# A change to a kernel

A Trainium2 kernel in Tile. Each change is traced through the code before it is run; then its result is given, and at the end why.

## The inputs

From the reference program:

~~~python
D_MODEL = 1024
BATCH = 1
SEQ = 512
DEPTH = 2
N_MIXERS = 4
HEAD_DIM = 64
ROPE_THETA = 500000.0
ROT_DIM = HEAD_DIM // 4
Q_BLOCK = 128
A_HEADS = 16
A_KV_HEADS = 4
A_WINDOW = 128
B_HEADS = 16
B_Q_RANK = 384
B_KV_RANK = 256
B_NOPE = 64
B_ROPE = 32
B_V = 64
C_HEADS = 16
C_KV_HEADS = 4
C_CMP_LEN = 32
C_CMP_STRIDE = 16
C_CMP_HIDDEN = 128
C_SEL_LEN = 64
C_N_SEL = 16
C_WINDOW = 512
D_HEADS = 8
D_SUB = 64
M_GROUPS = 4
M_PER_GROUP = 8
M_EXPERTS = M_GROUPS * M_PER_GROUP
M_TOPK = 2
M_HIDDEN = 512
LN_EPS = 1e-5
RMS_EPS = 1e-6
D_MIX = D_MODEL
N_GROUPS = 4
GROUP_WIDTH = D_MIX // N_GROUPS
N_HEADS_GROUP = GROUP_WIDTH // HEAD_DIM
CONF_KERNEL = 31
SHORT_KERNEL = 3
FFN_KERNEL = 3
D_FF = 2816
BLOCK_Q = 128
RET_CHUNK = 128
ROPE_BASE = 10000.0
NORM_EPS = 1e-6
N_IN_SLICES = 12
D_IN = N_IN_SLICES * GROUP_WIDTH
_drawn_inputs = setup_inputs
def setup_inputs(seed=0):
    out = dict(first_inputs(seed))
    for name, value in second_inputs(seed + 1).items():
        if name != "x":
            out[name + "_2"] = value
    return out
def setup_inputs(seed=0):
    import zlib
    import numpy as np
    out = dict(_drawn_inputs(seed))
    spreads = {}
    factors = {'b_q_norm': 7.01, 'b_kv_norm': 3.987, 'conf_dw_b_2': 2.848, 'conf_ln_b_2': 5.999}
    for name, (base, spread) in spreads.items():
        noise = np.random.default_rng([zlib.crc32(name.encode()), seed]).standard_normal(out[name].shape)
        drawn = base * np.exp(spread * noise) if base else spread * noise
        out[name] = jnp.asarray(drawn.astype(out[name].dtype))
    for name, factor in factors.items():
        out[name] = (out[name] * factor).astype(out[name].dtype)
    return out
~~~

## The kernel

This version passes the check below. Parts that the changes do not touch are left out, as marked.

~~~python
import math
from contextlib import ExitStack
import numpy as np
import concourse.bass as bass
import concourse.tile as tile
from concourse import mybir
from concourse.bass import ds
F32 = mybir.dt.float32
F32R = mybir.dt.float32r
BF16 = mybir.dt.bfloat16
I32 = mybir.dt.int32
U32 = mybir.dt.uint32
# ... lines 13 to 16 left out
T = 512
D = 1024
NT = 4
BIG = 1.0e30
LOW = -3.0e38
ALPHA = (2 * 2) ** 0.25
LN_EPS = 1e-5
# ... lines 24 to 38 stand in the diff
    pos = np.arange(T, dtype=f)
    def rope_table(inv):
        ang = (pos[:, None] * inv[None, :].astype(f)).astype(f).astype(np.float64)
# ... lines 42 to 61 left out
    c["t_iota"] = np.broadcast_to(np.arange(1, CAP + 1, dtype=f), (128, CAP)).copy()
    c["t_desc"] = np.broadcast_to(np.arange(8, 0, -1, dtype=f), (128, 8)).copy()
# ... lines 64 to 70 left out
    for h in range(4):
        lg = math.log1p(-2.0 ** (-5.0 - h))
        dec.append(np.where(x >= 0, np.exp(np.maximum(x, 0) * lg) * 0.125, 0.0))
    c["t_decay"] = np.stack(dec).astype(f)
    return c
class XT:
    def __init__(self, b, n):
        self.tiles = []
        self.grow(b, n)
    def grow(self, b, n):
        for i in range(0, n, 2):
            if n - i >= 2:
                self.tiles.append((b.bt([128, 2, T], F32R, "xh"), b.bt([128, 2, T], F32R, "xl")))
            else:
                t = b.bt([128, 2, T], F32R, "xhl")
                self.tiles.append((t[:, 0:1], t[:, 1:2]))
    def pair(self, k):
        return self.tiles[k // 2]
# ... lines 89 to 94 stand in the diff
        nc = self.nc
        pool = lambda n, **k: ctx.enter_context(tc.tile_pool(name=n, bufs=1, **k))
        self.cst = pool("cst")
        self.bigp = pool("bigp")
        self.wtp = pool("wtp")
        self.smp = pool("smp")
# ... lines 101 to 107 stand in the diff
        self.mhalf = self.cst.tile([128, 1], F32, name="mhalf")
        self.junk = self.cst.tile([128, 512], BF16, name="junk")
        nc.vector.memset(self.mhalf, -0.5)
        self.tq, self.pre_q, self.deferred = [], iter(()), []
        self.bg = iter(())
# ... lines 113 to 123 left out
    def nm(self, p):
        self.n += 1
        return f"{p}{self.n}"
    def bt(self, shape, dt=F32, name="b"):
        self.live += 1
        assert self.live <= NB, "big slots"
        return self.bigp.tile(shape, dt, name=self.nm(name), tag="big", bufs=NB)
    def free(self, n=1):
        self.live -= n
        assert self.live >= 0
        self.pump()
    def wt(self, shape, dt=F32, name="w"):
        return self.wtp.tile(shape, dt, name=self.nm(name), tag="wt", bufs=NWT)
    def sm(self, cols, name="s"):
        if cols <= 16:
            return self.smp.tile([128, cols], F32, name=self.nm(name), tag="sm", bufs=32)
        return self.smp.tile([128, cols], F32, name=self.nm(name), tag="sml", bufs=5)
    def ps(self, shape, name="p", dt=F32):
        return self.psp.tile(shape, dt, name=self.nm(name), tag="ps", bufs=8)
    def push(self, specs, cap):
        self.queue.extend((sp, cap) for sp in specs)
        self.pump()
    def recap(self, cap):
        self.queue = [(sp, cap) for sp, _ in self.queue]
        self.pump()
    def pump(self):
# ... lines 150 to 156 stand in the diff
            self.stream += cost
            st = self.bigp.tile(shape, F32, name=self.nm("st"), tag="big", bufs=NB)
            for dst, src in parts:
                self.nc.sync.dma_start(dst(st), src)
            self.ready.append([st, split, cost, 0])
    def split(self, e, eng=None):
        nc = self.nc
        assert self.live < NB, "big slots"
        st, _, _, _ = e
        shape = list(st.shape)
        hi = self.bigp.tile(shape, F32R, name=self.nm("hi"), tag="big", bufs=NB)
        lo = self.bigp.tile(shape, F32R, name=self.nm("lo"), tag="big", bufs=NB)
# ... lines 169 to 171 left out
    def part(self, name):
        self.prep_as = PREP[name]
        self.recap(self.prep_as[3])
    def prep(self, n=None, age=None, look=None):
        d = self.prep_as
        n, age, look = (d[i] if x is None else x for i, x in enumerate((n, age, look)))
        for e in self.ready[:look]:
            if n and e[1] and e[3] >= age:
                self.split(e)
                n -= 1
            e[3] += 1
    def take(self):
        assert self.ready, (self.live, self.stream)
        if self.ready[0][1]:
            self.split(self.ready[0], self.nc.vector)
        t, _, cost, _ = self.ready.pop(0)
        self.taken.append(cost)
        return t
    def done(self):
        n = sum(self.taken)
        self.taken = []
        self.stream -= n
        self.free(n)
# ... lines 195 to 205 left out
    def tm_block(self, xT, order, consume, n=512, lag=None, late=False, hooks={}):
# ... lines 207 to 210 left out
        for t in range(NT):
            s = slice(t * 128, (t + 1) * 128)
# ... lines 213 to 215 left out
            for i, k in enumerate(order):
# ... lines 217 to 231 left out
    def tm_block_k(self, xT, order, consume, n=512, pre=None):
        pp = [self.ps([128, 512])[:, :n] for _ in range(NT)]
        for i, k in enumerate(order):
            if i % 2 == 0:
                hi, lo = self.take()
            for t in range(NT):
                if pre and i == 0:
                    pre(t)
                s = slice(t * 128, (t + 1) * 128)
# ... lines 241 to 257 left out
    def split_to(self, *parts):
        for hi, _, src in parts:
            self.nc.scalar.activation(hi, src, AF.Copy)
        for hi, lo, src in parts:
            self.nc.vector.tensor_tensor(out=lo, in0=src, in1=hi.bitcast(F32), op=ALU.subtract)
# ... lines 263 to 269 left out
    def brow(self, *vs):
        t = self.bt([128, D], F32, "gb")
# ... lines 272 to 279 left out
    def ln_chunk(self, c, gb, between=None, st=None):
# ... lines 281 to 292 left out
        for s in (slice(0, 512), slice(512, 1024)):
            nc.vector.scalar_tensor_tensor(h[:, s], h[:, s], r, gb[1][:, s], op0=ALU.mult, op1=ALU.add)
    def rstd2(self, ss, eps):
# ... lines 296 to 298 left out
        nc.gpsimd.tensor_scalar(r, r, 1.0 / D, eps, op0=ALU.mult, op1=ALU.add)
        nc.gpsimd.tensor_tensor(r, r, self.mhalf, op=ALU.pow)
        return r
    def ln_parts(self, c, gb, su):
        nc = self.nc
        h = [self.h[c][:, q * 512:(q + 1) * 512] for q in range(2)]
        nm, v = self.sm(1), self.sm(2)
        nc.vector.tensor_scalar(nm, su[:, 0:1], su[:, 1:2], -1.0 / D, op0=ALU.add, op1=ALU.mult)
        for q in range(2):
            nc.scalar.activation(self.junk, h[q], AF.Square, bias=nm, accum_out=v[:, q:q + 1])
# ... lines 309 to 311 left out
        for q in range(2):
            nc.vector.scalar_tensor_tensor(x[q], h[q], nm, gb[0][:, q * 512:(q + 1) * 512], op0=ALU.add, op1=ALU.mult)
# ... lines 314 to 317 left out
    def t_chunk(self, srcs, c):
        nc = self.nc
        if self.xT is None:
            self.xT = XT(self, 8)
        xT = self.xT
        s = slice(c * 128, (c + 1) * 128)
        for j in range(2):
# ... lines 325 to 327 left out
            self.split_to(*((*(x[:, :, s] for x in xT.pair(4 * j + k)), p[:, k:k + 2]) for k in (0, 2)))
    def later(self, c, fn):
        self.tq.append((c, fn))
# ... lines 331 to 349 left out
        for _ in range(n):
# ... lines 351 to 353 left out
        for _ in range(n):
# ... lines 355 to 366 left out
    def specs_a(self):
# ... lines 368 to 371 left out
        for half in range(2):
            for gp in range(2):
                v = wo[gp * 512:(gp + 1) * 512, half * 512:(half + 1) * 512].rearrange("(q f d) c -> q d f c", q=2, f=4)
                for f in (0, 2):
                    o.append(([((lambda t, q=q: t[q * 64:(q + 1) * 64]), v[q][:, f:f + 2]) for q in range(2)], [128, 2, 512], True))
        return s, o
    def layer_a(self):
        nc, I = self.nc, self.I
# ... lines 380 to 383 left out
        self.push(s[:1], 20)
        for c in range(1, NT):
            nc.sync.dma_start(self.h[c], x[c * 128:(c + 1) * 128])
        self.push(s[1:4], 20)
# ... lines 388 to 390 left out
        self.push(s[4:], 16)
# ... lines 392 to 395 left out
        self.push(o, 12)
        xT = self.xT = XT(self, 8)
        kv = [self.bt([128, 2, 512], F32, "kv") for _ in range(2)]
        qq = [[self.bt([128, 2, 512], F32, "q") for _ in range(2)] for _ in range(2)]
        def eat(dst, nh):
            def f(t, p):
                d = dst[t // 2][:, t % 2]
                nc.scalar.copy(d, p)
# ... lines 404 to 409 left out
        self.split(self.ready[0], nc.vector)
# ... lines 411 to 413 left out
        for _ in self.tm_block_k(xT, k8, eat(kv, 4), pre=lambda t: arrive(t) if t >= AS else None):
# ... lines 415 to 418 left out
        kd = [self.bt([128, 2, 4, 2, 64], F32, "kd") for _ in range(2)]
# ... lines 420 to 423 left out
        kTs = [self.bt([128, 2, T], F32, "kT") for _ in range(2)]
        kT = [kTs[g // 2][:, g % 2] for g in range(4)]
        qT = []
        def tr_q(q):
            qTs = [self.bt([128, 2, T], F32, "qT") for _ in range(2)]
            qT.extend(qTs[j // 2][:, j % 2] for j in range(4))
            for j in range(4):
# ... lines 431 to 433 left out
                (nc.vector.tensor_copy if j % 2 else nc.scalar.copy)(qT[4 * q + j], p)
        def tr_k(g):
# ... lines 436 to 438 left out
            (nc.vector.tensor_copy if g % 2 else nc.scalar.copy)(kT[g], p)
# ... lines 440 to 443 left out
        for _ in q0:
            pass
        q1 = self.tm_block(xT, k8, eat(qq[1], 8))
# ... lines 447 to 453 stand in the diff
            return 256 if u % 4 else 128
        def S_(u, mid=None):
# ... lines 456 to 459 left out
            bs = slice(b * 128, (b + 1) * 128)
            mx, nm, es, sums = self.sm(8), self.sm(8), self.sm(8), self.sm(8)
            hs = slice(8 * q, 8 * q + 8)
            P[u] = {}
            for g in range(2):
                pe = [self.ps([128, 2, 256]) for _ in range(2)]
                for m in range(2):
                    for i in range(2):
                        r = slice(i * 64, (i + 1) * 64)
                        nc.tensor.matmul(pe[i][:, m, :wd], qT[4 * q + 2 * g + m][r, bs], kT[2 * q + g][r, kb0:kb0 + wd], start=True, stop=True)
# ... lines 470 to 478 left out
            nc.vector.scalar_tensor_tensor(nm, mx, scale, sink[:, hs], op0=ALU.mult, op1=ALU.max)
            nc.vector.tensor_tensor(out=es, in0=sink[:, hs], in1=nm, op=ALU.subtract)
            nc.vector.tensor_scalar(nm, nm, -1.0, None, op0=ALU.mult)
            st[u] = nm, es, sums
        def E_(u, i):
            nm, es, sums = st[u]
            for h in range(4 * i, 4 * i + 4):
                x = P[u][h]
                nc.scalar.activation(x, x, AF.Exp, bias=nm[:, h:h + 1], scale=scale, accum_out=sums[:, h:h + 1])
            if i:
                nc.scalar.activation(es, es, AF.Exp)
        def N_(u):
            nm, es, sums = st.pop(u)
# ... lines 492 to 501 left out
        def PT_(u):
            PT[u] = []
            nkb = width(u) // 128
            for gi in range(2):
                for kb in range(nkb):
                    pt = self.ps([128, 4, 128])
                    for hh in range(4):
                        nc.tensor.transpose(pt[:, hh], P[u][4 * gi + hh][:, kb * 128:(kb + 1) * 128], self.ident)
                    y = self.wt([128, 4, 128], F32, "PT")
                    (nc.vector.tensor_copy if kb else nc.scalar.copy)(y, pt)
                    PT[u].append(y)
            del P[u]
        def PV_(u):
            q, b = u // 4, u % 4
            nkb = width(u) // 128
            po = self.ps([128, 4, 128])
            for kb in range(nkb):
                tb = b + 1 - nkb + kb
                for gi in range(2):
                    g = 2 * q + gi
                    nc.tensor.matmul(po[gi * 64:(gi + 1) * 64], kv[tb // 2][:, tb % 2, 256 + g * 64:320 + g * 64], PT[u][gi * nkb + kb],
                                     start=(kb == 0), stop=(kb == nkb - 1))
            del PT[u]
            out[u] = po
# ... lines 526 to 533 stand in the diff
        next(q1)
        N_(0)
        S_(1)
        E_(1, 0)
        def attend():
# ... lines 539 to 545 stand in the diff
                    E_(u + 1, 1)
                if u < 6:
                    S_(u + 2, lambda: N_(u + 1))
# ... lines 549 to 554 left out
                if u == 1:
                    for _ in q1:
                        pass
                    self.free(8)
                    self.part("a")
                yield
                PV_(u)
                if u < 6:
                    E_(u + 2, 0)
# ... lines 564 to 570 stand in the diff
        def eat(half):
            def f(t, p):
                hc = self.h[t][:, half * 512:(half + 1) * 512]
                nc.vector.scalar_tensor_tensor(hc, hc, ALPHA, p, op0=ALU.mult, op1=ALU.add)
# ... lines 575 to 580 stand in the diff
        k8 = list(range(8))
        main = self.tm_block_k(oT, k8, eat(0))
        for i, _ in enumerate(side):
            for _ in range(at.get(i, 0)):
                next(main)
        for _ in main:
            pass
        self.free(nfree)
        self.recap(NB)
        for _ in self.tm_block(oT, k8, eat(1), hooks=self.hooks):
            pass
        self.free(2)
    def specs_moe(self, l):
        g, u, d = self.I["moe_w_gate"][l], self.I["moe_w_up"][l], self.I["moe_w_down"][l]
        s = []
        for p in range(NE // 2):
            for w in (g, u):
                for k in (0, 2, 4, 6):
                    for e in (2 * p, 2 * p + 1):
                        s.append(([(lambda t: t, w[e].rearrange("(p k) c -> p k c", k=8)[:, k:k + 2])], [128, 2, 512], False))
            for k in range(4):
                for e in (2 * p, 2 * p + 1):
                    s.append(([(lambda t: t, d[e].rearrange("(p k) c -> p k c", k=4)[:, k:k + 1])], [128, 1, 1024], False))
# ... lines 604 to 611 stand in the diff
        nc.sync.dma_start(self.wr[:, :, 4:36], I["moe_w_expert"][l].rearrange("(k p) c -> p k c", p=128))
        t = lambda n, *sh: self.rt.tile([128, NT, *sh], F32, name=self.nm(n), tag=n)
        self.rg = {n: t(n, w) for n, w in (("gl", 4), ("gy", 4), ("es", 8), ("m8", 8), ("ee", 16), ("top", 2), ("sel", 32), ("R", 32))}
        self.R = self.rg["R"]
        self.st0 = {"P": self.wt([128, NT, 2 * CAP], F32R, "P"), "px": [self.ps([128, 64, 8]) for _ in range(2)]}
        self.xr, self.pl = {}, {}
    def moe_x(self, c):
        nc = self.nc
        xs = self.xr[c] = []
        for j in range(2):
# ... lines 622 to 626 left out
            nc.scalar.copy(x, p)
            xs.append(x)
    def moe_logits(self, c):
# ... lines 630 to 636 left out
        nc.scalar.copy(lt, p)
# ... lines 638 to 640 left out
    def moe_route(self, c):
# ... lines 642 to 657 left out
        nc.scalar.copy(g["gl"][:, c], pl[:, 0:4])
# ... lines 659 to 662 left out
        ix = self.rt.tile([128, 8], U32, name=self.nm("ix"), tag="ix", bufs=4)
# ... lines 664 to 676 left out
    def moe_rank(self, c):
# ... lines 678 to 686 left out
        nc.vector.scalar_tensor_tensor(self.R[:, c:c + 2], pr, 1.0, sel[:, c:c + 2], op0=ALU.add, op1=ALU.mult)
        yield
        sh = [128, 2, 2, CAP]
        nc.vector.tensor_tensor(out=self.st0["P"][:, c:c + 2].rearrange("p c (e j) -> p c e j", e=2),
                                in0=self.R[:, c:c + 2, 0:2, None].to_broadcast(sh),
                                in1=self.iota[:, None, None, :].to_broadcast(sh), op=ALU.is_equal)
# ... lines 693 to 698 stand in the diff
        n = int(np.prod(shape[1:]))
        t = self.rt.tile([128, n], F32, name=self.nm("r"), tag="rs" if n <= 32 else "rb", bufs=5 if n <= 32 else 1)
        if len(shape) == 3:
            return t.rearrange("p (a b) -> p a b", a=shape[1])
        return t.rearrange("p (a b c) -> p a b c", a=shape[1], b=shape[2])
    def moe_weights(self):
# ... lines 705 to 730 left out
        Wt = self.rt.tile([128, NT, 32, 3], BF16, name=self.nm("Wt"), tag="Wt")
        for i in range(3):
            nc.vector.tensor_copy(Wt[:, :, :, i], w)
            if i < 2:
                nc.vector.tensor_tensor(out=w, in0=w, in1=Wt[:, :, :, i], op=ALU.subtract)
        self.Wt = Wt
    def moe_onehot(self, st):
        nc = self.nc
        P = st["P"] = self.wt([128, NT, 2 * CAP], F32R, "P")
        sh = [128, NT, 2, CAP]
        nc.vector.tensor_tensor(out=P.rearrange("p c (e j) -> p c e j", e=2), in0=st["R"][:, :, :, None].to_broadcast(sh),
# ... lines 742 to 746 left out
    def moe_pick(self, st, c, j):
        for n, src in enumerate((self.hh, self.hl)):
            self.nc.tensor.matmul(st["px"][j], st["P"][:, c], src[c][:, j * 512:(j + 1) * 512],
# ... lines 750 to 756 stand in the diff
            (nc.vector.tensor_copy if j else nc.scalar.copy)(o, i)
    def moe_gather(self, st):
# ... lines 759 to 764 left out
    def moe_back(self, st):
# ... lines 766 to 768 left out
        for c in range(NT):
            nc.tensor.matmul(pw, P16[:, c], st["W"][:, c], start=(c == 0), stop=(c == NT - 1))
        ws = self.sm(1)
        for e in range(2):
            r = slice(e * 64, (e + 1) * 64)
# ... lines 774 to 777 left out
        C = self.wt([128, NT, 128], F32R, "C")
        nc.scalar.copy(C, pc)
# ... lines 780 to 793 stand in the diff
        for k in range(0, 8, 2):
            we = [take(), take()]
            for kk in (k, k + 1):
                for e in range(2):
                    r = slice(e * 64, (e + 1) * 64)
                    nc.tensor.matmul(p[r], st["xT"][kk // 4][:, kk % 4, r], we[e][:, kk - k], start=(kk == 0), stop=(kk == 7))
# ... lines 800 to 810 left out
    def moe_hT(self, st):
# ... lines 812 to 816 left out
        nc.scalar.copy(st["hT"], p)
    def moe_down(self, st, take):
        nc = self.nc
        pd = [self.ps([128, 512]) for _ in range(2)]
        for k in range(4):
            we = [take(), take()]
            for j in range(2):
                for e in range(2):
                    r = slice(e * 64, (e + 1) * 64)
# ... lines 826 to 828 left out
        for j in range(2):
# ... lines 830 to 832 left out
            st["y"].append((yh, yl))
    def moe_combine(self, st, first, last=None):
# ... lines 835 to 850 left out
    def moe_start(self):
        nc, st = self.nc, self.st0
# ... lines 853 to 867 left out
        for c, (parts, shape, _) in enumerate(self.hs):
# ... lines 869 to 895 left out
    def moe_main(self, l, before, last):
        nc = self.nc
        np_ = NE // 2
        self.moe_start()
# ... lines 900 to 910 stand in the diff
            else:
                self.free(8)
                before()
            self.moe_gate(st, self.take)
# ... lines 915 to 921 stand in the diff
                self.moe_gather(nx)
# ... lines 923 to 930 stand in the diff
                    nc.gpsimd.tensor_tensor(out=self.h[c], in0=self.hh[c].bitcast(F32), in1=self.hl[c].bitcast(F32), op=ALU.add)
        self.moe_combine(sts[-1], False, last)
    def moe_most(self):
        nc = self.nc
        m = self.sm(1)
        nc.vector.tensor_reduce(m, self.R.rearrange("p c e -> p (c e)"), axis=AX, op=ALU.max)
        p = self.ps([128, 128])
        nc.tensor.transpose(p[:1], m, self.ident)
        self.most = self.rt.tile([1, 1], I32, name=self.nm("mi"), tag="mi")
        nc.vector.tensor_reduce(self.most, p[:1], axis=AX, op=ALU.max)
    def moe_overflow(self, l):
        nc, tc, I = self.nc, self.tc, self.I
        x = self.bigp.tile([128, 1024], F32, name=self.nm("Rx"), tag="big", bufs=NB)
        R = x[:, 0:128].rearrange("p (c e) -> p c e", c=NT)
        Wt, wx = (x[:, i:i + 192].bitcast(BF16).rearrange("p (c e k) -> p c e k", c=NT, k=3) for i in (128, 320))
        most = nc.values_load(self.most[0:1, 0:1], min_val=0, max_val=T)
        with tc.If(most > CAP):
            nc.vector.tensor_copy(R, self.R)
            nc.vector.tensor_copy(Wt, self.Wt)
            with tc.For_i(0, (T - 1) // CAP, 1):
                nc.vector.tensor_scalar(R, R, float(-CAP), None, op0=ALU.add)
                with tc.For_i(0, NE // 2, 1) as p:
                    def dyn():
# ... lines 954 to 958 left out
                        v = I["moe_w_down"][l].rearrange("(a two) (p k) c -> a two p k c", two=2, k=4)
                        for k in range(4):
# ... lines 961 to 974 stand in the diff
                    self.moe_gate(st, take)
                    self.moe_up(st, take)
# ... lines 977 to 980 left out
                    nc.vector.tensor_copy(tmp[:, :, 0:30], R[:, :, 2:32])
                    nc.vector.tensor_copy(tmp[:, :, 30:32], R[:, :, 0:2])
                    nc.vector.tensor_copy(R, tmp)
                    nc.vector.tensor_copy(wx[:, :, 0:30], Wt[:, :, 2:32])
                    nc.vector.tensor_copy(wx[:, :, 30:32], Wt[:, :, 0:2])
                    nc.vector.tensor_copy(Wt, wx)
    def specs_b(self):
        I = self.I
# ... lines 989 to 991 left out
        for i in range(4):
# ... lines 993 to 996 left out
            g.append((parts, [128, 2, 2, 4, 64], True))
        o = self.spec_tm(I["b_w_o"][0], 0) + self.spec_tm(I["b_w_o"][0], 512)
        return a, g, o
    def start_b(self):
        nc, I = self.nc, self.I
# ... lines 1002 to 1005 left out
        cq, ckv = XT(self, 3), XT(self, 2)
# ... lines 1007 to 1013 left out
        def down(t):
            self.flush(t)
            s = slice(t * 128, (t + 1) * 128)
# ... lines 1017 to 1021 left out
            for b in (1, 0) if t else (0, 1):
# ... lines 1023 to 1027 left out
                if b:
                    nc.scalar.copy(c1[:, :128], pp[1][:, :128])
# ... lines 1030 to 1043 left out
            def rest():
# ... lines 1045 to 1050 left out
                self.split_to(*((*(y[:, :, s] for y in x.pair(k)), src)
# ... lines 1052 to 1054 left out
        for t in range(NT):
            rest.append(down(t))
# ... lines 1057 to 1061 left out
        self.free(8)
        self.b0 = rt, cq, ckv, pkr, rest[3]
    def layer_b(self):
        nc, I = self.nc, self.I
        for _ in self.down:
# ... lines 1067 to 1072 left out
        ring = [self.bt([128, 2, T], F32, "kr") for _ in range(2)]
        def q_step(g, t, ws):
            if t == 0:
                Q[g] = [self.bt([128, 2, 2, 192], F32, "q") for _ in range(2)]
                ws += [self.take(), self.take()]
            s = slice(t * 128, (t + 1) * 128)
# ... lines 1079 to 1086 left out
            nc.scalar.copy(d.rearrange("p j (x d) -> p j x d", d=64)[:, :, 0:3:2],
# ... lines 1088 to 1097 left out
        def k_step(u, ws):
            if u % 2 == 0:
                ws.append(self.take())
# ... lines 1101 to 1108 left out
        def v_step(g, t, ws):
            hi, lo = ws[0]
            if t == 0:
                V[g] = self.bt([128, NT, 4, 64], F32, "v")
            s = slice(t * 128, (t + 1) * 128)
# ... lines 1114 to 1120 left out
            (nc.scalar.copy if t % 2 else nc.vector.tensor_copy)(V[g][:, t].rearrange("p h d -> p (h d)"), p)
# ... lines 1122 to 1133 left out
        def fill():
            for g in range(4):
                yield from group(g)
            self.free(5)
# ... lines 1138 to 1140 left out
        def T_(u):
            qT[u] = []
            for i in range(2):
# ... lines 1144 to 1149 left out
                qT[u].append(x[:m])
            if u % 2:
                del Q[u // 2]
                self.free(2)
        def blocks(big, small, i):
            return [big[:, 896:1024], small[:, 256 * i:256 * i + 256], big[:, 512:896], big[:, 0:512]]
        def S_(u):
# ... lines 1157 to 1160 left out
            for i in range(2):
                big = self.bt([128, D], F32, "P")
                p2, p3 = self.ps([128, 512]), self.ps([128, 512])
                src = [p2[:, 384:512], p1[:, 256 * i:256 * i + 256], p2[:, 0:384], p3]
                dst = blocks(big, small, i)
# ... lines 1166 to 1175 left out
                P[u].append(dst)
# ... lines 1177 to 1191 left out
                        nc.vector.tensor_scalar(x, x, r, None, op0=ALU.mult)
        def PT_(u):
            PT[u] = self.transpose_causal(P.pop(u))
# ... lines 1195 to 1201 stand in the diff
        next(fl), next(fl)
        rest3()
        for i in range(2):
            nc.scalar.copy(ring[1][:64, i], pkr[:64])
            nc.vector.tensor_copy(ring[0][64:96, i], pkr[64:96])
        for _ in range(8):
            next(fl)
        self.free(1)
        T_(0)
        st = S_(0)
        E_(0, *st)
        T_(1)
# ... lines 1214 to 1224 stand in the diff
                if u < 7:
                    E_(u + 1, *st)
                for i in range(5):
# ... lines 1228 to 1232 left out
                yield
                PV_(u)
            self.free(2)
# ... lines 1236 to 1242 stand in the diff
        n = 0
        for name in ("conf_dw_w", "conf_dw_b", "conf_ln_g", "conf_ln_b", "ret_norm_g", "sc_conv_w"):
            v = I[name + "_2"][l]
# ... lines 1246 to 1253 left out
    def columns(self, n, blocks, tag):
# ... lines 1255 to 1259 left out
        t = self.rt.tile([128, blocks, n], F32, name=self.nm("cp"), tag=tag)
# ... lines 1261 to 1273 left out
    def pre_start(self, c):
# ... lines 1275 to 1280 left out
        def parts():
# ... lines 1282 to 1285 left out
            if c == NT - 1:
                self.free(1)
# ... lines 1288 to 1290 left out
        for _ in range(n):
# ... lines 1292 to 1298 left out
    def post_norm(self, g, src, c, ss, sg):
# ... lines 1300 to 1303 left out
        nc.vector.tensor_scalar(ss[:, 2:3], ss[:, 0:1], ss[:, 1:2], 1.0 / D, op0=ALU.add, op1=ALU.mult)
        r = self.rstd(ss[:, 2:3], RMS_EPS)
        self.pre_finish(1)
        for s, y in ((slice(0, 512), sg), (slice(512, 1024), x)):
# ... lines 1308 to 1310 left out
    def fm_split(self, n, consume):
        ws = [self.take() for _ in range(n)]
        pp = [self.ps([128, T]) for _ in range(n)]
        for s in (slice(0, 256), slice(256, 512)):
            self.flush(1 if s.start == 0 else 3)
            xT = self.xT
            for i, ((hi, lo), p) in enumerate(zip(ws, pp)):
# ... lines 1318 to 1335 left out
    def mix(self, l):
        nc, I = self.nc, self.I
# ... lines 1338 to 1344 left out
        mT = XT(self, 0)
        mT.tiles = [None] * 4
        def put(k, hi_src, lo_eng=None):
            if mT.tiles[k // 2] is None:
                mT.tiles[k // 2] = (self.bt([128, 2, T], F32R, "mh"), self.bt([128, 2, T], F32R, "ml"))
# ... lines 1350 to 1353 left out
        def eat_c(i, p):
            if i < 2:
                x = self.wt([128, T], F32, "ci")
                nc.scalar.activation(x, p, AF.Tanh, scale=0.5)
                cin.append(x)
# ... lines 1359 to 1361 left out
        def taps():
            for m in range(2):
                a, x = self.wt([128, T], F32, "acc"), cin[m]
                acc.append(a)
# ... lines 1366 to 1372 left out
        xT = self.xT
        self.bg = taps()
        sqk = [self.bt([128, 2, T], F32, "sqk") for _ in range(2)]
        vs = self.bt([128, NT, 256], F32, "vs")
        rqt = [self.bt([128, NT, 256], F32, "rqt")]
        def sb(j):
# ... lines 1379 to 1382 left out
            for b in (3, 2, 0, 1):
                for i in range(2):
                    r = slice(i * 64, (i + 1) * 64)
                    nc.tensor.matmul(src[i][b], qT[r, b * 128:(b + 1) * 128], kT[r, :(b + 1) * 128], start=True, stop=True)
            part = lambda big, small, i: [big[:, 896:1024], small[:, i], big[:, 512:896], big[:, 0:512]]
            z, u, m = [], [], []
            for i in range(2):
                zb.append(self.bt([128, D], F32, "z"))
                z.append(part(zb[i], zs, i))
# ... lines 1392 to 1397 left out
            ub = [self.bt([128, D], F32, "u") for _ in range(2)]
# ... lines 1399 to 1436 left out
        S = [sb(0), sb(1)]
# ... lines 1438 to 1477 left out
        def ret(j):
# ... lines 1479 to 1486 left out
            S = []
            for i in range(2):
                big = self.bt([128, D], F32, "S")
# ... lines 1490 to 1494 left out
            po = self.causal_pv(S, lambda kb, i: vr[:, kb, (2 * j + i) * 64:(2 * j + i + 1) * 64])
# ... lines 1496 to 1575 left out
        R = [ret(0), ret(1)]
# ... lines 1577 to 1579 left out
        next(R[0])
        self.free(2)
        self.fm(xT, sc_c)
        next(R[0])
        self.fm(xT, sc_h)
        next(R[0])
        next(R[1])
        self.fm(xT, sc_h)
        next(R[0])
        next(R[1])
        self.fm(xT, r_g)
        next(R[1])
# ... lines 1592 to 1594 left out
        next(R[1])
# ... lines 1596 to 1603 left out
        self.free(8 + 3)
# ... lines 1605 to 1607 left out
        self.free(8)
    def out_norm(self, xT, order, g, parts=None):
# ... lines 1610 to 1619 left out
        def eat0(t, p):
            sss.append(self.sm(3))
            sg.append(self.post_half(gpost, add(0, t, p), t, sss[t]))
        def eat1(t, p):
# ... lines 1624 to 1629 left out
            if self.pre is not None:
                self.deferred.append(go)
        for _ in self.tm_block_k(xT, order, eat0):
            pass
        if parts is not None:
            self.free(2)
        for _ in self.tm_block(xT, order, eat1, lag=3, late=True):
            pass
        self.free(1 if parts is None else 3)
    def transpose_causal(self, P):
# ... lines 1640 to 1642 left out
        for i in range(2):
            for kbs in ((0,), (1, 3), (2,)):
# ... lines 1645 to 1657 left out
                (nc.scalar.copy if (kbs[0] + i) % 2 else nc.vector.tensor_copy)(x[:, :o], p[:, :o])
        return PT
    def causal_pv(self, PT, v):
        po = self.ps([128, T])
        for kb in range(NT):
            for i in range(2):
                self.nc.tensor.matmul(po[i * 64:(i + 1) * 64, kb * 128:], v(kb, i), PT[i][kb], start=(kb == 0), stop=(kb == NT - 1))
        return po
    def specs_ffn(self, l):
        I = self.I
# ... lines 1668 to 1673 left out
    def ffn(self, l):
        nc, I = self.nc, self.I
# ... lines 1676 to 1678 left out
        def eat(m):
            def g(p):
# ... lines 1681 to 1684 left out
                cc.append(y)
# ... lines 1686 to 1691 left out
                t = self.bt([128, 2, T], F32R, "a")
                aT[m - 22] = t[:, 0], t[:, 1]
                self.split_to((t[:, 0], t[:, 1], a))
# ... lines 1695 to 1700 left out
        f = [[self.bt([128, 2, 512], F32, "f") for _ in range(2)] for _ in range(2)]
        def put(half):
            def g(t, p):
                nc.scalar.copy(f[half][t // 2][:, t % 2], p)
# ... lines 1705 to 1708 left out
        self.free(FP)
# ... lines 1710 to 1712 left out
        self.free(8)
# ... lines 1714 to 1717 left out
        self.free(22 - FP)
    def run(self):
        nc, I = self.nc, self.I
        def to_moe(l):
# ... lines 1722 to 1731 stand in the diff
        def to_next(c):
            if c == 0:
                self.xT = None
            self.pre_start(c)
        for l in range(2):
# ... lines 1737 to 1741 left out
            def before():
                if l == 0:
                    a, g, o = self.specs_b()
                    self.xT = XT(self, 8)
                    self.down = self.start_b()
                    self.push(a, 12)
                    self.push(g, 16)
                    self.push(o, 8)
                else:
                    a, b, o = self.specs_mix(0)
                    self.push(a, 10)
                    self.push(b + o, 8)
# ... lines 1754 to 1757 left out
            def last(c, su):
# ... lines 1759 to 1809 left out
                if c == NT - 1:
                    self.pre_q = iter(())
                    self.free(2)
            self.moe_main(l, before, last)
        for l in range(2):
# ... lines 1815 to 1817 left out
            self.push(a + b, 8)
            self.push(o, 8)
            self.mix(l)
            if l == 0:
                self.pre = I["norm_mix_pre_2"][1]
                a, b, o = self.specs_mix(1)
                self.push(a + b + o, 8)
# ... lines 1825 to 1831 left out
def kernel(**inputs):
# ... lines 1833 to 1835 left out
    arrays, aps = {}, {}
    given = {n: np.ascontiguousarray(inputs[n]) for n in _INS}
    given.update(host_constants())
    for name, a in given.items():
        arrays[f"in_{name}_dram"] = a
        aps[name] = nc.dram_tensor(f"in_{name}_dram", a.shape, mybir.dt.from_np(a.dtype), kind="ExternalInput").ap()
    out = nc.dram_tensor("out_0_dram", (1, T, D), F32, kind="ExternalOutput").ap()
    with tile.TileContext(nc) as tc:
        with ExitStack() as ctx:
            Build(tc, aps, out, ctx).run()
    r = _run(nc, [arrays], core_ids=[0])
    return r.results[0]["out_0_dram"]
~~~

## The check

Each version is built for the chip and then run in the instruction-level simulator with its race detector on. The run must end, and the outputs must be finite and agree with the reference within bounds. A version can fail by a data race, a semaphore race, a deadlock, NaN or inf, wrong values, a read of memory that it has not written, or a refusal by the build. The simulator fills memory that was never written with NaN and refuses most reads of bytes that still belong to an earlier tile. Tile gives a tile its slot at its first write; tiles of one tag take their slots in the order in which the code first writes them, while other ready work may be reordered; a deadlock over slots is found when the kernel is built. The race detector takes semaphore waits and drains, with what follows from them, as order. Queue order serves between TensorE's matmuls and transposes, except in the row-tile case below; on another engine it does not order a compute instruction's write after an earlier compute instruction's read, whatever the distance. It also counts as data races, when nothing orders them, two engines on one PSUM bank and 32-partition quadrant, reads included; two matmuls from different row tiles of one tiling mode into one bank and quadrant; and two Pool instructions in which different Q7 cores both read or both write the same 16 partitions, the cores being counted from each operand's start partition. A wait on an engine's compute instruction covers its earlier compute instructions. Most reads of SBUF or PSUM bytes last written under another tensor's name are refused, padding included.

## Change 1, to the kernel above

~~~diff
--- before.py
+++ after.py
@@ -24,15 +24,16 @@
 RMS_EPS = 1e-6
 NE = 32
 CAP = 64
-NB = 36
-NWT = 17
+NB = 38
+NWT = 13
 OVERFLOW = True
+OP = 2
 FF = 2816
 FP = 14
 PREP = {"a": (1, 0, 5, 8), "b": (1, 0, 3, 8), "mix": (2, 1, 5, 12), "mixout": (1, 0, 4, 14), "ffn": (1, 1, 8, 8), "ffnout": (2, 0, 6, 12)}
 FL = 2
 AS = 4
-SB_PLAN = (0, 0, ("s", 6), (2, 0), 0, 1, (2, 2), 1, (3, 3), 1, (1, 2), 0, (2, 3), 0, (1, 3), 1, (2, 3), 1, (4, 3))
+SB_PLAN = (0, ("p", 2), 0, ("s", 6), (2, 0), 0, 1, (2, 2), 1, (3, 3), 1, (1, 2), 0, (3, 3), 0, (1, 3), 1, (1, 3), (1, 3), 1, (3, 3))
 def host_constants():
     c = {}
     f = np.float32
@@ -89,6 +90,25 @@
     def __getitem__(self, k):
         h, l = self.tiles[k // 2]
         return h[:, k % 2], l[:, k % 2]
+class Cols:
+    def __init__(self, aps):
+        self.aps = aps
+    def __getitem__(self, i):
+        s = i[1]
+        o = s.start % 256
+        return self.aps[s.start // 256][:, o:o + s.stop - s.start]
+class OT:
+    def __init__(self):
+        self.tiles = []
+    def grow(self, b):
+        self.tiles.append([[b.bt([128, 4, 256], F32R, "o") for _ in range(2)] for _ in range(2)])
+    def __getitem__(self, k):
+        return [Cols([t[i][:, k % 4] for t in self.tiles[k // 4]]) for i in range(2)]
+    def chunk(self, q, t):
+        o = t % 2 * 128
+        return [x[:, :, o:o + 128] for x in self.tiles[q][t // 2]]
+    def pairs(self, k):
+        return [[x[:, k % 4] for x in t] for t in self.tiles[k // 4]]
 class Build:
     def __init__(self, tc, I, out, ctx):
         self.tc, self.nc, self.I, self.out = tc, tc.nc, I, out
@@ -101,7 +121,7 @@
         self.rt = pool("rt")
         self.psp = pool("psp", space=PSUM)
         ctx.enter_context(tc.manual_schedule())
-        self.live = self.stream = self.n = 0
+        self.live = self.stream = self.n = self.held = 0
         self.queue, self.ready, self.taken = [], [], []
         self.prep_as = PREP["a"]
         self.h = [self.cst.tile([128, D], F32, name=f"h{c}") for c in range(NT)]
@@ -150,7 +170,7 @@
         while self.queue:
             (parts, shape, split), cap = self.queue[0]
             cost = 2 if split else 1
-            if self.live + cost + split > NB or self.stream + cost > cap:
+            if self.live + cost + split > NB - self.held or self.stream + cost > cap:
                 return
             self.queue.pop(0)
             self.live += cost
@@ -447,7 +467,8 @@
         next(q1)
         tr_q(0)
         self.free(2)
-        oT = XT(self, 4)
+        oT = OT()
+        oT.grow(self)
         scale = 0.125
         P, PT, st, out, gb = {}, {}, {}, {}, []
         def width(u):
@@ -526,8 +547,7 @@
         def O_(u):
             q, b = u // 4, u % 4
             po = out.pop(u)
-            bs = slice(b * 128, (b + 1) * 128)
-            self.split_to(*((*(x[:, :, bs] for x in oT.pair(4 * q + k)), po[:, k:k + 2]) for k in (0, 2)))
+            self.split_to((*oT.chunk(q, b), po))
         S_(0)
         E_(0, 0)
         E_(0, 1)
@@ -539,7 +559,7 @@
             for u in range(8):
                 if u == 2:
                     tr_q(1)
-                    oT.grow(self, 4)
+                    oT.grow(self)
                     gb.extend([self.brow(I["ln_g"][0, 0]), self.brow(I["ln_b"][0, 0])])
                 PT_(u)
                 if u < 7:
@@ -564,7 +584,6 @@
             O_(7)
             yield
         self.proj_ln(oT, gb, attend(), {6: 1, 7: 1}, 12)
-        self.free(8)
     def proj_ln(self, oT, gb, side, at, nfree):
         nc = self.nc
         st = [self.sm(12) for _ in range(NT)]
@@ -575,6 +594,8 @@
                 if half:
                     self.ln_chunk(t, gb, st=st[t])
                     self.after(t)
+                    if t % 2:
+                        self.free(4)
                 else:
                     self.ln_half(t, 0, st[t])
             return f
@@ -604,8 +625,7 @@
         return s
     def moe_begin(self, l):
         nc, I = self.nc, self.I
-        self.hh = [self.bt([128, D], F32R, "hh") for _ in range(NT)]
-        self.hl = [self.bt([128, D], F32R, "hl") for _ in range(NT)]
+        self.hh, self.hl = [], []
         self.wr = self.wt([128, 8, 64], F32, "wr")
         nc.gpsimd.memset(self.wr[:, :, 36:64], 0.0)
         nc.sync.dma_start(self.wr[:, :, 0:4], I["moe_w_group"][l].rearrange("(k p) c -> p k c", p=128))
@@ -693,6 +713,8 @@
         yield
     def moe_parts(self, c):
         nc = self.nc
+        self.hh.append(self.bt([128, D], F32R, "hh"))
+        self.hl.append(self.bt([128, D], F32R, "hl"))
         nc.scalar.activation(self.hh[c], self.h[c], AF.Copy)
         nc.gpsimd.tensor_tensor(out=self.hl[c], in0=self.h[c], in1=self.hh[c].bitcast(F32), op=ALU.subtract)
     def rtile(self, shape):
@@ -750,7 +772,7 @@
                                   start=(c == 0 and n == 0), stop=(c == NT - 1 and n == 1))
     def moe_xg(self, st, j):
         nc = self.nc
-        if j == 0:
+        if "xg" not in st:
             st["xg"] = [self.wt([128, 4, 128], F32, "xg") for _ in range(2)]
         for kh in range(2):
             o, i = st["xg"][kh][:, :, j * 64:(j + 1) * 64], st["px"][j][:, :, kh * 4:(kh + 1) * 4].rearrange("s p k -> s k p")
@@ -780,14 +802,13 @@
         st.update(ws=ws, C=C)
     def moe_xT(self, st):
         nc = self.nc
-        st["xT"] = []
+        if "xT" not in st:
+            st["xT"] = [self.wt([128, 4, 128], F32, "xT") for _ in range(2)]
         for kh in range(2):
             p = self.ps([128, 4, 128])
             for k in range(4):
                 nc.tensor.transpose(p[:, k], st["xg"][kh][:, k], self.ident)
-            x = self.wt([128, 4, 128], F32, "xT")
-            (nc.vector.tensor_copy if kh else nc.scalar.copy)(x, p)
-            st["xT"].append(x)
+            (nc.vector.tensor_copy if kh else nc.scalar.copy)(st["xT"][kh], p)
     def moe_in(self, st, take):
         nc = self.nc
         p = self.ps([128, 512])
@@ -900,11 +921,11 @@
         sts = [{"R": self.R[:, :, 2 * p:2 * p + 2], "W": self.Wt[:, :, 2 * p:2 * p + 2]} for p in range(np_)]
         sts[0].update(self.st0)
         for p, st in enumerate(sts):
-            if p == 2:
+            if p == OP:
                 self.moe_combine(sts[p - 1], False)
                 if OVERFLOW:
                     self.moe_overflow(l)
-                self.recap(28)
+                self.recap(NB - 8)
             nx = sts[p + 1] if p + 1 < np_ else None
             if nx:
                 self.moe_onehot(nx)
@@ -915,7 +936,7 @@
             if p == 0:
                 self.moe_back(st)
                 self.moe_most()
-            if p and p != 2:
+            if p and p != OP:
                 self.moe_combine(sts[p - 1], p == 1)
             self.moe_up(st, self.take)
             if nx:
@@ -923,8 +944,8 @@
             self.moe_hT(st)
             if nx:
                 self.moe_xT(nx)
-            if p == 1:
-                self.recap(24)
+            if p == OP - 1:
+                self.recap(NB - 13)
             self.moe_down(st, self.take)
             if p == 0:
                 for c in range(NT):
@@ -961,14 +982,16 @@
                             for e in range(2):
                                 yield v[ds(p, 1), e, :, k:k + 1], [128, 1, 1024]
                     it = dyn()
-                    dy = [self.bigp.tile([128, 1024], F32, name=self.nm("dy"), tag="big", bufs=NB) for _ in range(2)]
+                    dy = [self.bigp.tile([128, 1024], F32, name=self.nm("dy"), tag="big", bufs=NB) for _ in range(4)]
+                    xg, xT = ([t[:, 512 * i:512 * i + 512].rearrange("p (k c) -> p k c", k=4) for i in range(2)] for t in dy[2:])
+                    dy = dy[:2]
                     def take():
                         src, shape = next(it)
                         dy.append(dy.pop(0))
                         t = dy[-1].rearrange("p (k c) -> p k c", k=shape[1])
                         nc.sync.dma_start(t, src.rearrange("a p k c -> (a p) k c"))
                         return t
-                    st = {"R": R[:, :, 0:2], "W": Wt[:, :, 0:2]}
+                    st = {"R": R[:, :, 0:2], "W": Wt[:, :, 0:2], "xg": xg, "xT": xT}
                     self.moe_onehot(st)
                     self.moe_gather(st)
                     self.moe_xT(st)
@@ -1195,7 +1218,7 @@
             self.free(2)
         def PV_(u):
             po = self.causal_pv(PT.pop(u), lambda kb, i: V[u // 2][:, kb, 2 * (u % 2) + i])
-            self.split_to((*oT[u], po))
+            self.split_to(*((*x, po[:, 256 * i:256 * i + 256]) for i, x in enumerate(oT.pairs(u))))
             if u % 2:
                 del V[u // 2]
                 self.free(1)
@@ -1214,11 +1237,11 @@
         for _ in range(4):
             next(fl)
         N_(0, st[1])
-        oT = XT(self, 0)
+        oT = OT()
         def attend():
             for u in range(8):
-                if u % 2 == 0:
-                    oT.grow(self, 2)
+                if u % 4 == 0:
+                    oT.grow(self)
                 if u < 7:
                     st = S_(u + 1)
                 PT_(u)
@@ -1236,7 +1259,6 @@
             yield
         gb = [self.brow(I["ln_g"][1, 0]), self.brow(I["ln_b"][1, 0])]
         self.proj_ln(oT, gb, attend(), {6: 2, 7: 1}, 0)
-        self.free(8)
     def load_mix_params(self, l):
         I = self.I
         raw = self.wt([128, 256], F32, "raw")
@@ -1722,10 +1744,12 @@
             def f(c):
                 if c == 0:
                     self.moe_begin(l)
+                    self.held = 4
                     s = self.specs_moe(l)
                     self.hs = s[16:20]
-                    self.push(s[:16] + s[20:], 28)
+                    self.push(s[:16] + s[20:], NB - 8)
                 if c > 1:
+                    self.held -= 2
                     self.moe_parts(c - 2)
             return f
         self.hooks = {}
~~~

### Trace

1. The diff in order.
- `NB` 36→38, `NWT` 17→13, `OP = 2`: slot counts of tags "big" and "wt".
- `SB_PLAN`: new order plus `("p", 2)`.
- `Cols`, `OT`: attention output as four `[128, 4, 256]` F32R tiles per `grow`, split by time half.
- `held`: subtracted from `NB` in `pump`.
- Layer a: `oT`, `O_`, second `grow`; the trailing `free(8)` goes.
- `proj_ln`: `free(4)` at odd t of the second half.
- `moe_begin`/`moe_parts`: hh and hl allocated per chunk.
- `moe_xg`, `moe_xT`: tiles taken from `st` if present.
- `moe_main`: `OP`, `recap(NB - 8)`, `recap(NB - 13)`.
- `moe_overflow`: four dy tiles, two of them carrying xg and xT.
- Layer b: `PV_`, `grow` every four u, `free(8)` gone.
- `to_moe`: `held` 4, then down by 2 twice.

2. Space. A big tile such as `[128, 2, 512]` F32 is 4096 bytes per partition, and `[128, 4, 256]` F32R is also 4096. Growth is 2·4096 − 4·2048 = 0 bytes, if no unseen wt shape is larger or smaller at the maximum. No growth.

3. Does `OT` index correctly? `tiles[q][t // 2]` is `[hi, lo]`. `chunk(1, 3)`: half 1, o = 128, view `[128, 4, 128]`, matching `po` `[128, 4, 128]`. The old code put column k of `po` at row 4q+k; `__getitem__(4q+k)` picks `tiles[q][half][i][:, k]`. `Cols[:, 256:384]` gives half 1, o = 0, width 128; `384:512` gives o = 128. `s = slice(t * 128, (t + 1) * 128)` never crosses 256. `proj_ln` hands `oT` only to `tm_block_k` and `tm_block`; their use of `xT[k]` stands in left-out lines, but the printed `s` is what `Cols` expects.

4. Layer b: `pairs(u)` gives two `[hi, lo]` pairs of `[128, 256]`, fed by `po[:, 0:256]` and `po[:, 256:512]`. u = 0 and u = 4 grow; `PV_(3)` uses `tiles[0]`, `PV_(4)` `tiles[1]`, grown before the yield. All four tiles of each group are fully written by u = 3 and u = 7. ACT and DVE read one bank of `po`; Tile orders them, as it tracks dependencies per bank.

5. Can the earlier `grow` break `assert self.live <= NB`? At u = 0 the old code allocated gb 2, oT 2 and P 2 after its last free, so live was at most 30 there. A split spec is refused only from live + 3 > 36, that is 34, so the old stream was stopped by its cap and not by `NB`. The same cap holds, and 30 + 8 = 38. At u = 4 the old code added 2 + 2, so live was at most 32, again below 34; 32 + 6 = 38. Closed by the increase of `NB`.

6. Are the `oT` frees early? In `eat(1)` at t = 1, the matmuls of t = 0 and 1 have been emitted, and the two time-half-0 pairs of both q are read by no later t. `free(4)` counts those four tiles; t = 3 frees the rest. Total 8, equal to the removed `free(8)` in both layers. The count is only accounting; the slot itself is released by the tile's accessors.

7. The hh and hl budget. At c = 0 `held = 4`, so the stream stops at live 34. At c = 2 `held` is 2 and two tiles are added: at most 36. At c = 3 `held` is 0 and two more: at most 38. Suspicion: after `free(4)` at t = 3 the pump could refill to 38, leaving nothing for parts 2 and 3. The cap is `NB - 8` = 30: hh/hl 4 + gb 2 + stream 30 = 36. `proj_ln` then ends with `self.free(2)`: 34. Parts 2 and 3 add four: 38, within the assertion. Nothing else can be live, likely, since `proj_ln` frees `oT`, gb and the `nfree` tiles. The calls for chunks 2 and 3 are in left-out `moe_start` lines; appending fits `self.hh[c]` if they run in order.

8. Who frees hh and hl? `self.free(8)` in the last trip of `moe_main`, unchanged; four calls of `moe_parts` allocate eight. The lists are reset in `moe_begin`, so layer 1 starts empty. Writers still precede `moe_pick` as before, because the writes are in the same function as the allocation.

9. Overflow. At p = 1 `recap(25)`; the stream may stand at 30, and `moe_down` takes 8 one-slot tiles, leaving at most 25 after the refill. At p = 2 there are 25 + hh/hl 8 = 33, plus Rx 1 and dy 4: 38 exactly. The generator unpacks two lists from `dy[2:]`, evaluated before `dy = dy[:2]`; `take` rotates the two remaining. xg and xT views are `[128, 4, 128]` F32 at columns 0–511 and 512–1023. `moe_xg` writes columns 0–63 and 64–127 of both, so `moe_xT` reads only written bytes. `st` holds both keys, so no wt tile is taken.

10. Does 13 wt slots suffice? Overflow loses xg 2 and xT 2: 17 − 4 = 13. In the main loop around `moe_combine(sts[p - 1])` the printed holders are y 4, C 2, xT 2, P 1 and gate intermediates of one or two, about 11. Around `moe_down`: C 2, xT 2, hT 1, y 4, that is 9. Layer a holds at most 4 "PT" tiles per u, released by `PV_` before the next. Layer b's allocations in `transpose_causal` and `T_`, and mix's small tiles, lie in left-out lines; about 10 seems likely in b. No printed line shows 14 held.

11. `SB_PLAN`. Zeros 5 and 5, ones 5 and 5, first counts of the pairs 17 in each: the plan still advances both generators and the filler equally. The interpreter of `("p", 2)` is left out; nothing printed decides it.

12. `moe_xT` in the normal path creates both wt tiles before the first write, but writes them in the same order 0, 1, so slot order is unchanged. `"xg" not in st` creates at the first j, the same point as `j == 0` when j runs upward. Each `st` is its own dict, so no key survives to another pair; `st0` is rebuilt per layer.

13. Weighing. No certain fault was met. The riskiest new access is the dy-backed xg and xT in the overflow loop, closed by both 64-column halves being written by `moe_xg` and by the count 25 + 8 + 5 = 38. The remaining risk is a slot deadlock over 13 wt tiles in unseen parts of mix or layer b, then a refusal over `("p", 2)`. The forecast is a pass.

Verdict before the run: it passes the check (chance of passing: 75 in 100).

### Result

The version passed the check.

## Why change 1 passed

A near version deadlocked:

~~~text
DeadlockException: Deadlock detected!
Tile Rx539_2473 (needed by I-2488, BassTileConditionalBlock from kernel.py::947) is waiting for a slot of tag 'big' of pool 'bigp' (bufs=36); only 32 of that tag's slots are held (by hh343_1720, hh356_1775, hh387_1882, hh394_1903, hl344_1721, hl357_1776, hl388_1883, hl395_1904, st469_2217, st470_2219, st471_2225, st472_2227, st480_2250, st481_2252, st482_2258, st483_2260, st484_2266, st485_2268, st486_2274, st487_2276, st498_2317, st499_2319, st500_2325, st501_2327, st502_2333, st503_2335, st504_2341, st505_2343, st523_2421, st524_2423, st525_2429, st526_2431), but this control-flow block can' [cut]
[cut]
~~~

From that version to this one (the hunks that bear on the fault; 12 others are left out):

~~~diff
--- before.py
+++ after.py
@@ -25,7 +25,8 @@
 NE = 32
 CAP = 64
-NB = 36
-NWT = 17
+NB = 38
+NWT = 13
 OVERFLOW = True
+OP = 2
 FF = 2816
 FP = 14
@@ -924,6 +945,6 @@
             if nx:
                 self.moe_xT(nx)
-            if p == 1:
-                self.recap(24)
+            if p == OP - 1:
+                self.recap(NB - 13)
             self.moe_down(st, self.take)
             if p == 0:
~~~

The tightest place is the overflow block at `p == OP`. Rx (1 tile) and the dy list (`for _ in range(4)`) must all get "big" slots inside `tc.If`, while hh, hl and prefetched weights hold theirs outside. `self.recap(NB - 13)` with `NB = 38` limits the stream to 25: 25 + 8 + 1 + 4 = 38, exactly the pool.

The near version must already have had the four dy tiles: that hunk is not among those printed as bearing on the fault, and with two dy tiles the block would have needed only three of the four free slots. It kept `NB = 36` and `self.recap(24)`. Its message lists 32 holders: 4 hh, 4 hl and 24 st, which is the cap. Adding Rx and four dy makes 37 against `bufs=36`, one slot short. Rx is the tile named, although four slots were free; likely the build counts the block's five tiles together, as the text is cut there. The earlier kernel, with two dy tiles, needed 24 + 8 + 3 = 35 of 36.

The message is cut before it says why, but it points to this rule: a control-flow block needs slots that holders outside it do not give up. The -13 is hh/hl 8, Rx 1 and dy 4; at `NB = 36` it would give 23 and fit as well (not run). The moved `OT` frees do not enter this sum.

On a chip. No chip run of this version is shown, and a pass in the simulator leaves that open.

The trace in hindsight. Step 9 decided it: 25 + 8 + 5 = 38 is right, and the near run's 24 + 8 + 5 = 37 over 36 confirms the way of counting. Step 10's "about 10 seems likely" and its 17 − 4 = 13 are guesses over left-out lines. Step 11's "the filler equally" rests on an unseen interpreter: first counts are 17 and 17, but second counts sum to 19 before and 22 now. Step 7 relies on left-out calls for chunks 2 and 3, and its "Nothing else can be live" is inferred. The pass settles these doubts for the build and simulator: 13 wt slots suffice, `("p", 2)` is accepted, and no assertion on live tiles fires.

To carry over. When a change adds tiles inside a Tile conditional block, and the block first writes fewer tiles of the tag than its `bufs`, as with "big" here, add every tile of that tag the block first writes to the slots still held outside it, and check that the prefetch cap leaves that many of the tag's `bufs`.
